# A change to a kernel

A Trainium2 kernel in raw Bass. Each change is traced through the code before it is run; then its result is given, and at the end why.

## The inputs

From the reference program:

~~~python
D_MODEL = 1024
BATCH = 1
SEQ = 512
DEPTH = 1
CHUNK = 64
EPS = 1e-6
POOL_WINDOWS = (2, 4, 8, 16)
POOL_WIDTH = D_MODEL
POOL_GROUP = POOL_WIDTH // len(POOL_WINDOWS)
LRU_WIDTH = D_MODEL
LRU_BLOCKS = 16
LRU_BLOCK = LRU_WIDTH // LRU_BLOCKS
CONV_WIDTH = 4
LRU_C = 8.0
SB_HEADS = 8
SB_HEAD_DIM = 128
SB_WIDTH = SB_HEADS * SB_HEAD_DIM
Q_BLOCK = 128
N_BRANCH = 3
IN_COLS = POOL_WIDTH + LRU_WIDTH + 3 * SB_WIDTH + N_BRANCH * D_MODEL
D_FF = ((8 * D_MODEL + 3 * 256 - 1) // (3 * 256)) * 256
DEPTH_2 = 2
ROPE_THETA = 10000.0
NORM_EPS = 1e-6
F32 = jnp.float32
SSM_HEAD_DIM = 64
SSM_HEADS = D_MODEL // SSM_HEAD_DIM
SSM_INNER = SSM_HEADS * SSM_HEAD_DIM
SSM_STATE = 128
SSM_GROUPS = 2
SSM_CONV_CH = SSM_INNER + 2 * SSM_GROUPS * SSM_STATE
DIFF_HEAD_DIM = 64
DIFF_HEADS = D_MODEL // (2 * DIFF_HEAD_DIM)
DIFF_WIDTH = DIFF_HEADS * 2 * DIFF_HEAD_DIM
EVEN_SIZES = (SSM_INNER, SSM_CONV_CH, SSM_HEADS, DIFF_WIDTH, DIFF_WIDTH, DIFF_WIDTH)
S5_WIDTH = D_MODEL // 2
def setup_inputs(seed=0):
    out = dict(first_inputs(seed))
    for name, value in second_inputs(seed + 1).items():
        if name != "x":
            out[name + "_2"] = value
    return out
def setup_inputs(seed=0):
    import zlib
    import numpy as np
    out = dict(_drawn_inputs(seed))
    spreads = {}
    factors = {'norm_mix': 2.905,
     'b_gate': 8.0,
     'b_rg': 8.0,
     'b_ig': 8.0,
     'q_norm': 8.0,
     'k_norm': 8.0,
     'norm_ffn': 3.538,
     'norm_mix_2': 6.0,
     'ev_conv_b_2': 21.839,
     'ev_d_skip_2': 200.0,
     'ev_gate_norm_2': 32.447,
     'ev_subln_2': 36.679,
     'od_lam_re_2': 64.0,
     'od_lam_im_2': 42.28,
     'od_log_step_2': 49.848,
     'od_b_re_2': 60.496,
     'od_b_im_2': 56.696,
     'od_c_re_2': 59.36,
     'od_c_im_2': 57.288,
     'od_d_skip_2': 49.288,
     'od_b_glu_2': 200.0,
     'od_q_norm_2': 47.436,
     'od_kv_norm_2': 47.797,
     'norm_ffn_2': 7.887,
     'norm_final_2': 191.746}
    for name, (base, spread) in spreads.items():
        noise = np.random.default_rng([zlib.crc32(name.encode()), seed]).standard_normal(out[name].shape)
        drawn = base * np.exp(spread * noise) if base else spread * noise
        out[name] = jnp.asarray(drawn.astype(out[name].dtype))
    for name, factor in factors.items():
        out[name] = (out[name] * factor).astype(out[name].dtype)
    return out
~~~

## The kernel

This version passes the check below. Parts that the changes do not touch are left out, as marked.

~~~python
from contextlib import ExitStack
from itertools import chain
import numpy as np
import concourse.bass as bass
from concourse import mybir
F32 = mybir.dt.float32
F32R = mybir.dt.float32r
I32 = mybir.dt.int32
ALU = mybir.AluOpType
ACT = mybir.ActivationFunctionType
AX = mybir.AxisListType
P = 128
S = 512
D = 1024
KT = D // P
# ... lines 16 to 22 left out
NS = 5
# ... lines 24 to 59 left out
    + tiles_of("od_in") + tiles_of("uq") + tiles_of("uk") + tiles_of("uv") + tiles_of("glu")
# ... lines 61 to 83 left out
def last_panel(name, t=-1):
    return PARTS[name, t % STAGE[name][0]][-1][0]
# ... lines 86 to 100 left out
TAPS = 4
CH = S // TAPS
# ... lines 103 to 127 left out
TWO_PI = 2.0 * np.pi
ONE_TURN = float(np.nextafter(np.float32(TWO_PI), np.float32(0)))
# ... lines 130 to 132 left out
MAGIC = 1.5 * 2.0**23
# ... lines 134 to 172 left out
        self.eng, self.sem, self.count = eng, sem, 0
# ... lines 174 to 178 left out
    for _ in range(n):
# ... lines 180 to 182 left out
    ends, at = [], 0
# ... lines 184 to 186 left out
    done, at = {}, 0
# ... lines 188 to 194 left out
def build(nc, xt, weights, vectors, late, consts, masks, w_gates, positions, out):
    ctx = ExitStack()
    with ctx:
        def sb(name, shape, dt=F32):
            return ctx.enter_context(nc.sbuf_tensor(name, shape, dt))
        def sem(name):
            return ctx.enter_context(nc.semaphore(name))
        X = sb("X", [P, KT, S])
# ... lines 203 to 209 left out
        T = sb("T", [P, 4, S])
        ACC = sb("ACC", [P, S])[:]
        SQ = sb("SQ", [P, S])[:]
        R = sb("R", [P, S])[:]
        small = sb("small", [P, 256])
        cols = sb("cols", [P, 24])
        RT = cols[:, 0:4]
# ... lines 217 to 226 left out
        ps = ctx.enter_context(nc.psum_tensor("ps", [P, 8, S], F32))
        def vec(name, i=0, n=1):
            at = VCOL[name][0] + i
            return V_[:, at:at + n]
        def con(name, rows=slice(0, P)):
            at, n = CCOL[name]
            return C_[rows, at:at + n]
        def mask(name):
            at, n = MCOL[name]
            return CR[:, at:at + n]
# ... lines 237 to 244 left out
        def area(at, *shape):
            n = int(np.prod(shape))
            assert at + n <= ARENA, (at, n)
            return shaped(A[:, at:at + n], shape)
        def rounded(at, n=S):
# ... lines 250 to 253 left out
        def parts_at(hi, lo, step_hi=S, step_lo=S):
# ... lines 255 to 258 left out
        VN = area(8192, 2, ST, S)
# ... lines 260 to 267 left out
        SQH = [area(XC_AT, S), area(XC_AT + S, S)]
# ... lines 269 to 285 left out
        XDT = area(XDT_AT, ST, D)
        TRI = [0, 512, 896, 1152, 1280]
        GM = area(GM_AT, 2, TRI[4])
        CS = area(CS_AT, TRI[4])
# ... lines 290 to 296 left out
        VD = [area(at + 4 * S, ST, 2 * P) for at in QV_AT]
        COS, SIN = area(27648, S), area(28160, S)
        POS, ANG, ANG2 = area(24576, S), area(25088, S), area(25600, S)
        EX = area(18432, 4, S)
# ... lines 301 to 305 left out
        OD = area(0, 10, S)
        GS = area(0, 4, S)
        UU = area(5120, 16, CH)
        DIRECT = area(7168, 16, TAPS, 32)
        BW_AT = 9216
        BW = area(BW_AT, 2, 16, P)
# ... lines 312 to 317 stand in the diff
        RQ = area(19968, S)
        LATE_ = area(22528, NL)
        QR = area(22528, 2, S)
        BB = area(24240, 2, 16, TAPS, 16)
# ... lines 322 to 328 stand in the diff
        YC = parts_at(13312, 13312 + 2048)
        YD = parts_at(5120, 7168)
        def h_tile(i):
            return H32[:, i // 8, i % 8, :]
        def four(t):
            return t.rearrange("p (q k) -> p q k", q=4)
        def by_tap(t):
# ... lines 336 to 348 stand in the diff
            at = LCOL[name][0] + i
            return LATE_[:, at:at + n]
        DTN = small[:, 64:128].rearrange("p (t h) -> p t h", t=ST)
# ... lines 352 to 359 stand in the diff
        w_hi_ready = [sem(f"w_hi_ready{i}") for i in range(NS)]
        w_ready = [sem(f"w_ready{i}") for i in range(NS)]
# ... lines 362 to 370 left out
        s_small, s_od = sem("small_ready"), sem("od_ready")
# ... lines 372 to 393 left out
        s_ang, s_sin = sem("angles_ready"), sem("sines_ready")
        s_qc, s_vd, s_rot, s_rotf, s_roped = (sem("qk_copied"), sem("v_copied"), sem("rotated"), sem("rotated_read"),
                                              sem("roped"))
        s_sc, s_mx, s_ex, s_pn, s_tr, s_pt, s_dv, s_osq, s_os, s_orms, s_or, s_osp, s_og, s_yb = (
# ... lines 398 to 400 left out
        s_s5p, s_s5a, s_s5t, s_s5w, s_bu, s_buf, s_tab, s_tabx, s_hs, s_ys, s_s5z = (
            sem("s5_params"), sem("s5_params_act"), sem("s5_turned"), sem("s5_in_weights"), sem("bu_ready"),
            sem("bu_read"), sem("table_angles"), sem("tables_ready"), sem("scans_ready"), sem("s5_out_ready"),
            sem("s5_zeroed"))
        s_s5b, s_s5c, s_tapped, s_direct, s_hre, s_him = (
# ... lines 406 to 412 stand in the diff
        block = ctx.enter_context(nc.Block())
        def r(ap):
# ... lines 415 to 437 left out
        def _(sp):
            def panel(p):
                if p >= NS:
                    sp.wait_ge(gemm_done, p - NS + 1)
                src = weights[PSTART[p]:PSTART[p] + P * PSIZE[p]].rearrange("(p c) -> p c", p=P)
                sp.dma_start(w_raw[:, p % NS, 0:PSIZE[p]], src).then_inc(w_loaded[p % NS], 16)
# ... lines 444 to 476 stand in the diff
            sp.wait_ge(s_out, 16 * KT)
        @block.gpsimd
        def _(pool):
            state = {"lo": 0}
            def lo_to(end):
                for p in range(state["lo"], min(end, PANELS)):
                    n = PSIZE[p] // 2
                    pool.wait_ge(w_hi_ready[p % NS], p // NS + 1)
                    for c in (slice(0, n), slice(n, 2 * n)):
                        sub = nc.gpsimd.tensor_tensor(w_lo[:, p % NS, c], w_raw[:, p % NS, c],
                                                      w_hi[:, p % NS, c].bitcast(F32), ALU.subtract)
                    sub.then_inc(w_ready[p % NS], 1)
                state["lo"] = max(state["lo"], end)
            lo_to(last_panel("down2") + 3)
            pool.wait_ge(gemm_done, last_panel("down2") + 1)
            for at, n in ((BW_AT, 4096), (13312, 5120)):
# ... lines 493 to 508 stand in the diff
                    pool.wait_ge(s_ys, s - 1)
                h_im = S5H[s % 2][1]
                nc.gpsimd.tensor_tensor(h_im, g_re, sn, ALU.mult)
                nc.gpsimd.tensor_tensor(S5T[1], g_im, cs, ALU.mult).then_inc(s_him, 1)
# ... lines 513 to 516 left out
        def _(pe):
            mm_ = nc.tensor.matmul
            def units(tile, x, arrive=None):
# ... lines 520 to 523 left out
                for p, k0, n in PARTS[tile]:
                    pe.wait_ge(w_ready[p % NS], p // NS + 1)
                    for k in range(k0, k0 + n):
# ... lines 527 to 532 left out
                        mm = mm_(ps[:, bank, :], r(wl), xh, start=False, stop=(k == kt - 1))
                        if k == k0 + n - 1:
                            mm.then_inc(gemm_done, 1)
                        yield
            def token_units(tile, x):
                kt = PARTS[tile][-1][1] + PARTS[tile][-1][2]
                for bank, use in USE[tile]:
                    if use:
                        pe.wait_ge(bank_free[bank], use)
                for q in range(ST):
                    o = ps[:, USE[tile][q // 2][0], 256 * (q % 2):256 * (q % 2) + 256]
                    for p, k0, n in PARTS[tile]:
                        pe.wait_ge(w_ready[p % NS], p // NS + 1)
                        for k in range(k0, k0 + n):
                            c = slice(256 * (k - k0), 256 * (k - k0) + 256)
                            wh, wl = w_hi[:, p % NS, c], w_lo[:, p % NS, c]
                            xh, xl = r(x[0](k)[:, P * q:P * q + P]), r(x[1](k)[:, P * q:P * q + P])
                            mm_(o, xh, r(wh), start=(k == 0), stop=False)
                            mm_(o, xh, r(wl), start=False, stop=False)
                            mm = mm_(o, xl, r(wh), start=False, stop=(k == kt - 1))
                            if q == ST - 1 and k == k0 + n - 1:
                                mm.then_inc(gemm_done, 1)
                            if k % 2:
                                yield
            def tile(name, t, x, arrive=None):
                for _ in units((name, t), x, arrive):
                    pass
# ... lines 560 to 562 left out
            def norm_cols(n, bank=6):
                pe.wait_ge(s_acc, NORM[n] + 1)
                for b in range(ST):
                    mm = mm_(ps[:, bank, b:b + 1], ACC[:, P * b:P * b + P], con("ones")[:, 0:1], start=True, stop=True)
                mm.then_inc(s_ncol, 1)
            def norm_spread(n, bank=7, rt=RT):
# ... lines 569 to 571 left out
                for b in range(ST):
                    mm = mm_(ps[:, bank, P * b:P * b + P], rt[:, b:b + 1].to_broadcast([P, P]), con("ident"),
                             start=True, stop=True)
                mm.then_inc(s_nspread, 1)
            def head_sums(i):
# ... lines 577 to 581 left out
                mm.then_inc(s_hnmm, 1)
            def head_spread(i):
# ... lines 584 to 590 left out
                mm.then_inc(s_hnb, 1)
# ... lines 592 to 825 left out
            def value_sums(head):
# ... lines 827 to 835 left out
                mm.then_inc(s_dv, 1)
            def square_sum(head):
# ... lines 838 to 841 left out
                mm.then_inc(s_os, 1)
            def root_spread(head):
# ... lines 844 to 847 left out
                mm.then_inc(s_osp, 1)
            def attend_diff(fill):
                scores(0)
                for c in range(32):
# ... lines 852 to 860 left out
                    for kb in range(i + 1):
                        mm = nc.tensor.transpose(ps[:, 6, P * kb:P * kb + P], EX[:, 2 * (c % 2), P * kb:P * kb + P],
                                                 con("ident"))
                    mm.then_inc(s_tr, 1)
# ... lines 865 to 890 left out
            tile("od_in", 2, HX)
            norm_spread("mix3")
            for t in (3, 4, 5):
                tile("od_in", t, HX)
            pe.wait_ge(s_s5b, 1)
            pe.wait_ge(s_s5c, 1)
            skip = LCOL["skip"][0]
            mm_(ps[:, 4, :], con("ident", slice(96, 128)), LATE_[96:128, skip:skip + S], start=True, stop=False)
            for t in range(16):
                for c in range(2):
                    mm = mm_(ps[:, 4, 32 * t:32 * t + 32], BW[:, c, t, :], C0[:, c, t, :], start=False,
                             stop=(t == 15 and c == 1))
            mm.then_inc(s_tapped, 1)
            def turn_b(b):
# ... lines 905 to 908 left out
                for q in range(4):
                    n = 4 * b + q
                    mm = nc.tensor.transpose(ps[:, 5 - b % 2, P * q:P * q + P], BW[:, n // 16, n % 16, :], con("ident"))
                mm.then_inc(s_s5t, 1)
            tile("od_in", 6, HX)
            for b in range(4):
                turn_b(b)
            tile("od_in", 7, HX)
# ... lines 917 to 919 left out
            tile("od_in", 8, HX)
            norm_spread("cq")
            tile("od_in", 9, HX)
            norm_cols("ckv")
            norm_spread("ckv")
# ... lines 925 to 931 stand in the diff
                                 UU[:, 4 * s + q, :], start=True, stop=True)
                mm.then_inc(s_bu, 1)
            def outputs_of(s):
                h_re, h_im = S5H[s % 2]
                if s:
                    pe.wait_ge(s_gelu, s)
                pe.wait_ge(s_hre, s + 1)
                pe.wait_ge(s_him, 2 * s + 2)
                for q in range(4):
# ... lines 941 to 943 left out
                    mm = mm_(ps[:, 2, at + 1:at + CH], CW[:, 1, t, :], h_im[:, at:at + CH - 1], start=False, stop=True)
                mm.then_inc(s_ys, 1)
            def rotate_mla(i):
                if i:
                    pe.wait_ge(s_rotf, 16 + i)
                    pe.wait_ge(s_qc, 16 + i)
                else:
# ... lines 951 to 956 stand in the diff
            inputs_of(0)
# ... lines 958 to 961 left out
            for t in range(3):
                tile("uq", t, QC)
            pe.wait_ge(s_s5c, 2)
# ... lines 965 to 1002 stand in the diff
                        mm = mm_(ps[64 * a:64 * a + 64, 3, P * kb:S], VM[:, kb, 64 * h:64 * h + 64],
                                 probs_mla(pair, a)[:, kb, P * kb:S], start=(kb == 0), stop=(kb == 3))
                mm.then_inc(s_dv, 1)
            def fill_mla():
                pe.wait_ge(s_yg, 4)
                for t in range(4):
                    yield from units(("glu", t), YG)
                pe.wait_ge(s_yc, 4)
                for t in range(8):
                    yield from units(("out3a", t), YC)
            for b in range(2):
# ... lines 1014 to 1019 stand in the diff
                pair, i = divmod(s, 4)
                n = MLA_FILL[s]
# ... lines 1022 to 1027 stand in the diff
                    pe.wait_ge(s_pt, 32 + s)
                for a in range(2):
                    for kb in range(i + 1):
                        mm = nc.tensor.transpose(ps[:, 6 + a, P * kb:P * kb + P], T[:, 2 * (s % 2) + a, P * kb:P * kb + P],
                                                 con("ident"))
                mm.then_inc(s_tr, 1)
# ... lines 1034 to 1044 left out
        def _(act):
# ... lines 1046 to 1048 left out
            def hi_to(end):
                for p in range(state["hi"], min(end, PANELS)):
                    act.wait_ge(w_loaded[p % NS], 16 * (p // NS + 1))
                    nc.scalar.copy(w_hi[:, p % NS, 0:PSIZE[p]], w_raw[:, p % NS, 0:PSIZE[p]]
                                   ).then_inc(w_hi_ready[p % NS], 1)
                state["hi"] = max(state["hi"], end)
            def finished(name, t):
                hi_to(last_panel(name, t) + 4)
                act.wait_ge(gemm_done, last_panel(name, t) + 1)
# ... lines 1058 to 1064 left out
            def root(n, bank=6):
                act.wait_ge(s_ncol, NORM[n] + 1)
                A_(ROOT, ps[:, bank, 0:4], ACT.Sqrt, bias=con("eps"), scale=1.0 / NORMS[NORM[n]][2]).then_inc(s_root, 1)
            def x_squares(name, n):
                for t in range(8):
                    hi_to(last_panel(name, t) + 4)
# ... lines 1071 to 1083 stand in the diff
            act.wait_ge(s_con, 16)
            def copy_qk(half, t):
                name = ("qk_a", "qk_b")[half]
                i, (bank, _) = 8 * half + t, USE[name, t][0]
# ... lines 1088 to 1091 left out
            def copy_rows(tile, dst, ready, rms=True):
                for q in range(ST):
                    bank = USE[tile][q // 2][0]
                    link(A_(dst(q), ps[:, bank, 256 * (q % 2):256 * (q % 2) + 256], ACT.Copy,
                            scale=RT[:, q:q + 1] if rms else 1.0))
                    if q % 2:
                        act.sem_inc(bank_free[bank], 1)
                act.sem_inc(ready, 1)
# ... lines 1100 to 1106 left out
            A_(HS, small[:, 96:128], ACT.Sqrt, bias=con("eps"), scale=1.0 / P).then_inc(s_hnrms, 1)
# ... lines 1108 to 1111 left out
            def log_terms(c):
# ... lines 1113 to 1118 left out
                A_(t, t, ACT.Ln, bias=1.0).then_inc(s_l, 1)
            def attend(half, beside):
# ... lines 1121 to 1124 left out
                for c in range(first, end):
# ... lines 1126 to 1133 left out
                    A_(WT[:, TRIK[j]:TRIK[j] + w], T[:, 2 + c % 2, 0:w], ACT.Exp).then_inc(s_w, 1)
            def beside_a(s):
# ... lines 1136 to 1142 left out
                if s == 12:
                    act.wait_ge(s_hnq, 2)
                    A_(HS, small[:, 96:128], ACT.Sqrt, bias=con("eps"), scale=1.0 / P).then_inc(s_hnrms, 1)
# ... lines 1146 to 1158 left out
            def gate_sigmoid(i, t):
# ... lines 1160 to 1162 left out
                A_(T[:, q, :], T[:, q, :], ACT.Sigmoid, bias=vec("b_gate", 8 * i + t)).then_inc(s_sig, 1)
                hi_to(last_panel(f"gate{i}", t) + 5)
            def lru_acts(j):
# ... lines 1166 to 1179 left out
                for t, q in pair:
                    A_(T[:, 2 + q, :], T[:, 2 + q, :], ACT.Sqrt, scale=-1.0).then_inc(s_lsq, 1)
# ... lines 1182 to 1257 left out
            for s in range(32):
# ... lines 1259 to 1262 left out
                for a in range(2):
                    act.wait_ge(s_seg, 2 * s + a + 1)
                    A_(T[:, 2 * (s % 2) + a, 0:w], ps[:, 4 + a, 0:w], ACT.Exp,
                       bias=CN[:, i, 2 * pair + a:2 * pair + a + 1]).then_inc(s_e, 1)
# ... lines 1267 to 1276 left out
            def exponentials(c):
# ... lines 1278 to 1281 left out
                for a in range(2):
                    b = 50 + 4 * (c % 2) + a
                    link(A_(EX[:, 2 * (c % 2) + a, 0:w], ps[:, 4 + a, 0:w], ACT.Exp,
                            scale=0.125, bias=small[:, b:b + 1], accum_out=small[:, b + 2:b + 3]))
                    act.sem_inc(s_ex, 1)
# ... lines 1287 to 1296 left out
            def head_root(head):
                act.wait_ge(s_os, head + 1)
                A_(cols[:, 12:16], ps[:, 7, 0:4], ACT.Sqrt, bias=con("eps"), scale=1.0 / P).then_inc(s_orms, 1)
# ... lines 1300 to 1320 left out
            def s5_scales(j):
# ... lines 1322 to 1325 left out
                if j == 4:
                    act.wait_ge(s_s5p, 1)
                    link(A_(s5[:, 1], s5[:, 1], ACT.Exp))
                    link(A_(s5[:, 3], s5[:, 2], ACT.Sin))
                    link(A_(s5[:, 4], s5[:, 2], ACT.Sin, scale=0.5))
                    act.sem_inc(s_s5a, 1)
            ffn(2, "mix3", s5_scales)
# ... lines 1333 to 1354 stand in the diff
                for c, name in enumerate(("c_re", "c_im")):
                    spread = A_(C0[rows, c, :, 16 * half:16 * half + 16], col(name)[rows], ACT.Copy, scale=(1.0, -1.0)[c])
            spread.then_inc(s_s5c, 1)
            for half in range(2):
                rows = slice(64 * half, 64 * half + 64)
                for c in range(2):
# ... lines 1361 to 1371 stand in the diff
            for t in range(4, 7):
# ... lines 1373 to 1382 stand in the diff
                hi_to(last_panel("od_in", t) + 4)
                act.wait_ge(s_od, t + 1)
# ... lines 1385 to 1391 stand in the diff
                finished(name, t)
                dst = KN[:, t, :] if name == "uk" else QR[:, t, :] if t < 2 else QN[:, t - 2, :]
                link(nc.scalar.copy(dst, ps[:, bank, :]))
                act.sem_inc(bank_free[bank], 1)
                if name == "uq" and t < 2:
                    act.sem_inc(s_qc, 1)
                hi_to(last_panel(name, t) + 5)
# ... lines 1399 to 1424 stand in the diff
                act.wait_ge(s_mx, 32 + s + 1)
                if s >= 2:
# ... lines 1427 to 1433 stand in the diff
                for name, t in DONE_MLA.get(s, []):
                    hi_to(last_panel(name, t) + 5)
                    if name == "glu":
                        bank = USE[name, t][0][0]
# ... lines 1438 to 1444 stand in the diff
            for s in range(16):
                pair, i = divmod(s, 4)
# ... lines 1447 to 1452 stand in the diff
                for a in range(2):
                    copied = nc.scalar.copy(probs_mla(pair, a)[:, 0:i + 1, P * i:P * i + P],
# ... lines 1455 to 1461 left out
        def _(dve):
# ... lines 1463 to 1468 left out
            def split(dst, k, src, s):
                hi, lo = dst[0](k), dst[1](k)
                link(v.tensor_copy(hi, src))
                link(v.tensor_tensor(lo, src, hi.bitcast(F32), ALU.subtract))
                dve.sem_inc(s, 1)
            def scaled(dst, k, src, gain, s):
                hi, lo = dst[0](k), dst[1](k)
                link(v.tensor_scalar(hi, src, gain, None, ALU.mult))
                link(v.scalar_tensor_tensor(lo, src, gain, hi.bitcast(F32), ALU.mult, ALU.subtract))
                dve.sem_inc(s, 1)
            def add_square(n, k):
                dve.wait_ge(s_sq, SQ_BASE[n] + k + 1)
                link(v.tensor_tensor(ACC, ACC, SQ, ALU.add))
                dve.sem_inc(s_sqadd, 1)
                if k == NORMS[NORM[n]][1] - 1:
                    dve.sem_inc(s_acc, 1)
# ... lines 1485 to 1521 left out
            def log1p(out_, e, t, t2):
                for _ in log1p_steps(out_, e, t, t2):
# ... lines 1524 to 1533 stand in the diff
            log1p(small[:, 16:24], small[:, 8:16], small[:, 32:40], small[:, 40:48])
            link(v.tensor_scalar(small[:, 0:8], vec("lru_lambda", 0, 8), -1.0, 0.0, ALU.mult, ALU.max))
# ... lines 1536 to 1569 left out
            def keep(c):
# ... lines 1571 to 1582 left out
                v.tensor_tensor(sp_[:, 0:P], sp_[:, 0:P], con("causal01"), ALU.mult).then_inc(s_sp, 1)
# ... lines 1584 to 2002 left out
            def od(t):
                scaled_out("od_in", t, OD[:, t, :])
                dve.sem_inc(s_od, 1)
# ... lines 2006 to 2019 stand in the diff
                link(v.tensor_copy(hi, src))
                link(v.tensor_tensor(lo, src, hi.bitcast(F32), ALU.subtract))
# ... lines 2022 to 2025 left out
            for half in range(2):
                rows = slice(64 * half, 64 * half + 64)
                for c in range(2):
                    link(v.tensor_copy(BW[rows, c].rearrange("p t (j h n) -> p t j h n", j=TAPS, h=2)[:, :, :, half, :],
                                       BB[rows, c]))
            dve.sem_inc(s_s5b, 1)
            od_taps(2)
# ... lines 2033 to 2040 stand in the diff
            dve.wait_ge(s_tapped, 1)
            def tapped(rows):
                return ps[rows, 4, :].rearrange("p (t c) -> p t c", t=16)
            link(v.tensor_copy(DIRECT[:, :, 3, :], tapped(slice(0, P))))
            for i in range(3):
                for j in range(i + 1):
                    lag = 3 - i + j
                    link(v.tensor_copy(DIRECT[32 * j:32 * j + 32, :, i, :], tapped(slice(32 * lag, 32 * lag + 32))))
            dve.sem_inc(s_direct, 1)
            od(6)
# ... lines 2051 to 2056 stand in the diff
            copy_rms("cq", RQ)
            add_square("ckv", 1)
# ... lines 2059 to 2065 left out
            def rope_mla(i):
# ... lines 2067 to 2070 left out
                dve.sem_inc(s_rotf, 1)
# ... lines 2072 to 2074 left out
            def recurrence(s):
# ... lines 2076 to 2097 left out
                link(v.tensor_tensor(h_re, g_re, cs_, ALU.mult))
                link(v.tensor_tensor(tmp, g_im, sn_, ALU.mult))
# ... lines 2100 to 2115 stand in the diff
                split_gelu(m)
            def mla_maxima(s):
                b = 50 + 4 * (s % 2)
                for a in range(2):
                    dve.wait_ge(s_sc, 64 + 2 * s + a + 1)
                    link(v.tensor_reduce(small[:, b + a:b + a + 1], ps[:, 4 + a, 0:P * (s % 4) + P], AX.X, ALU.max))
                v.tensor_scalar(small[:, b:b + 2], small[:, b:b + 2], -96.0 ** -0.5, None, ALU.mult).then_inc(s_mx, 1)
            def mla_tile(pair):
                dve.wait_ge(s_dv, 8 + pair + 1)
                split(YD, pair, ps[:, 3, :], s_ym)
# ... lines 2126 to 2137 stand in the diff
                link(v.tensor_tensor(X[:, t, :], X[:, t, :], ps[:, bank, :], ALU.add))
                dve.sem_inc(bank_free[bank], 1)
# ... lines 2140 to 2149 left out
            for s in range(16):
# ... lines 2151 to 2153 left out
                dve.wait_ge(s_ex, 64 + 2 * s + 2)
# ... lines 2155 to 2173 left out
def pack(inputs):
# ... lines 2175 to 2178 left out
    def padded(w, heads, width, at, to=P):
# ... lines 2180 to 2183 left out
    uq = f["od_w_uq_2"][0].reshape(384, 8, 96)
    uq_nope, uq_rope = uq[:, :, :64].reshape(384, 512), uq[:, :, 64:].reshape(384, 256)
    ukv = f["od_w_ukv_2"][0].reshape(256, 8, 128)
    uk = np.ascontiguousarray(ukv[:, :, :64]).reshape(256, 512)
    uv = np.ascontiguousarray(ukv[:, :, 64:]).reshape(256, 512)
# ... lines 2189 to 2223 left out
        for at in (0, 32, 64):
# ... lines 2225 to 2239 left out
        "b_glu": tiles(f["od_b_glu_2"]), "od_q_norm": tiles(f["od_q_norm_2"]),
# ... lines 2241 to 2246 left out
    for row in range(32):
# ... lines 2248 to 2253 left out
        "time": np.tile(np.arange(0, S, TAPS, dtype=np.float32), (P, 1)), "skip": skip.reshape(P, 512),
# ... lines 2255 to 2280 left out
~~~

## The check

Each version is built for the chip and then run in the instruction-level simulator with its race detector on. The run must end, and the outputs must be finite and agree with the reference within bounds. A version can fail by a data race, a semaphore race, a deadlock, NaN or inf, wrong values, a read of memory that it has not written, or a refusal by the build. The simulator fills memory that was never written with NaN and refuses most reads of bytes that still belong to an earlier tile.

## Change 1, to the kernel above

~~~diff
--- before.py
+++ after.py
@@ -312,6 +312,8 @@
         CW = area(13312, 2, 16, P)
         C0 = area(17408, 2, 16, 32)
         SG = [area(17408, S), area(17920, S)]
+        POWERS = area(28336, 21, 16)
+        HALF_B = POWERS[:, 16, 0:4]
         KN = area(18432, 4, S)
         COSM, SINM = area(20480, S), area(20992, S)
         POSM, ANGM, ANGM2 = area(21504, S), area(22016, S), area(19968, S)
@@ -322,7 +324,6 @@
         CC = area(26288, 2, 16, TAPS, 16)
         QN = area(24240, 4, S)
         VM = area(26288, ST, S)
-        POWERS = area(28336, 21, 16)
         QC = (lambda k: rounded(18432 + S * k)), (lambda k: rounded(S * (4 + k)))
         KC = (lambda k: rounded(21504 + S * k)), (lambda k: rounded(S * (7 + k)))
         YG = parts_at(BW_AT, BW_AT + 2048)
@@ -336,13 +337,15 @@
             return t.rearrange("p (i k) -> p k i", i=TAPS)
         def in_time(t):
             return t.rearrange("p (k i) -> p k i", i=TAPS)
-        TURN, WHOLE = T[:, 2, :], T[:, 3, :]
-        SINES = [[T[:, 0, :], T[:, 1, :]]] + [[h_tile(2 * i), h_tile(2 * i + 1)] for i in range(3)]
+        TURNS = [area(26288 + S * s, S) for s in range(4)]
+        WHOLES = [area(24240 + S * s, S) for s in range(4)]
+        SINES = [[T[:, 0, :], T[:, 1, :]], [T[:, 2, :], T[:, 3, :]], [h_tile(0), h_tile(1)], [h_tile(2), h_tile(3)]]
         S5X = [h_tile(6), h_tile(7)]
         S5G = [h_tile(8), h_tile(9)]
         S5H = [[h_tile(10 + 2 * i), h_tile(11 + 2 * i)] for i in range(2)]
         S5T = [h_tile(14), h_tile(15)]
         S5_BANKS = (4, 6)
+        MLA_BANKS = (4, 5, 2)
         def probs_mla(pair, a):
             return H32[:, pair % 2, 4 * a:4 * a + 4, :]
         def lvec(name, i=0, n=1):
@@ -352,8 +355,7 @@
         CN = small[:, 128:192].rearrange("p (t h) -> p t h", t=ST)
         HS = small[:, 64:96]
         s5 = small[:, 64:256].rearrange("p (a b) -> p a b", a=12)
-        s_moved = [sem(f"quarter_moved{i}") for i in range(4)]
-        X_MOVED, U_MOVED, GELU_MOVED = 16, 16 + 256, 16 + 512
+        s_xin = [sem(f"x_loaded{i}") for i in range(4)]
         s_vec, s_con, s_msk, s_late, s_gw, s_pos = (sem("vectors_loaded"), sem("consts_loaded"), sem("masks_loaded"), sem("late_loaded"),
                                              sem("gate_w_loaded"), sem("positions_loaded"))
         w_loaded = [sem(f"w_loaded{i}") for i in range(NS)]
@@ -406,7 +408,7 @@
             sem("b_spread"), sem("c_spread"), sem("taps_ready"), sem("direct_ready"), sem("states_re_ready"),
             sem("states_im_ready"))
         s_yc = sem("y_s5_ready")
-        s_turn, s_whole, s_gelu = sem("turns_ready"), sem("whole_turns_ready"), sem("gelu_ready")
+        s_turn, s_gelu, s_regrouped, s_gs = sem("turns_ready"), sem("gelu_ready"), sem("s5_regrouped"), sem("s5_copied")
         s_yg, s_gsig, s_ym, s_mq = sem("glu_in_ready"), sem("glu_gate_ready"), sem("y_odd_ready"), sem("latents_ready")
         s_vm = sem("v_mla_ready")
         s_fin, s_out = sem("final_ready"), sem("out_stored")
@@ -444,33 +446,15 @@
             def x_part(i):
                 sp.dma_start(X[:, 2 * i:2 * i + 2, :],
                              xt[2 * P * i:2 * P * i + 2 * P, :].rearrange("(k p) s -> p k s", p=P)
-                             ).then_inc(s_moved[i], 16)
+                             ).then_inc(s_xin[i], 16)
+            panel(0)
             x_part(0)
-            panel(0)
             panel(1)
             x_part(1)
             x_part(2)
             x_part(3)
-            def u_by_tap(m):
-                sp.wait_ge(s_od, m + 1)
-                for q in range(4):
-                    for j in range(TAPS):
-                        sp.dma_start(UU[32 * j:32 * j + 32, 4 * m + q, :], OD[32 * q:32 * q + 32, m, CH * j:CH * j + CH]
-                                     ).then_inc(s_moved[m], 16)
-            def gelu_by_channel(m):
-                sp.wait_ge(s_gelu, m + 1)
-                for q in range(4):
-                    for i in range(TAPS):
-                        sp.dma_start(GS[32 * q:32 * q + 32, m, CH * i:CH * i + CH], UU[32 * i:32 * i + 32, 4 * m + q, :]
-                                     ).then_inc(s_moved[m], 16)
-            gelu_after = (("uq", 2), ("uq", 5), ("uk", 3), ("uv", 1))
             for p in range(2, PANELS):
                 panel(p)
-                for m in range(4):
-                    if p == last_panel("od_in", m) + NS:
-                        u_by_tap(m)
-                    if p == last_panel(*gelu_after[m]) + NS:
-                        gelu_by_channel(m)
             for k in range(KT):
                 sp.wait_ge(s_fin, k + 1)
                 sp.dma_start(out[P * k:P * k + P, :], area(S * k, S)).then_inc(s_out, 16)
@@ -493,16 +477,9 @@
                 nc.gpsimd.memset(A[:, at:at + n], 0.0).then_inc(s_s5z, 1)
                 lo_to(state["lo"] + 1)
             nc.gpsimd.memset(A[:, 7168:7168 + 2048], 0.0).then_inc(s_s5z, 1)
-            lo_to(last_panel("od_in", 4))
-            def fractions(s):
-                pool.wait_ge(s_whole, s + 1)
-                nc.gpsimd.tensor_tensor(TURN, TURN, WHOLE, ALU.subtract).then_inc(s_tab, 1)
-            fractions(0)
             lo_to(last_panel("od_in") + 3)
             for s in range(4):
                 (sn, cs), (g_re, g_im) = SINES[s], S5G
-                if s < 3:
-                    fractions(s + 1)
                 lo_to(last_panel(("uq", "uq", "uk", "uv")[s], (1, 4, 2, 1)[s]) + 3)
                 pool.wait_ge(s_hs, s + 1)
                 if s >= 2:
@@ -925,7 +902,7 @@
             def inputs_of(s):
                 if s >= 2:
                     pe.wait_ge(s_buf, s - 1)
-                pe.wait_ge(s_moved[s], U_MOVED)
+                pe.wait_ge(s_od, s + 1)
                 for c in range(2):
                     for q in range(4):
                         mm = mm_(ps[:, S5_BANKS[s % 2] + c, CH * q:CH * q + CH], BW[:, c, 4 * s + q, :],
@@ -951,6 +928,19 @@
                     pe.wait_ge(s_od, 10)
                 mm_(ps[:, 3, :], con("rot32"), QR[:, i - 1, :] if i else OD[:, 9, :], start=True, stop=True
                     ).then_inc(s_rot, 1)
+            def regroup(m):
+                pe.wait_ge(s_gelu, m + 1)
+                if m:
+                    pe.wait_ge(s_yg, m)
+                    pe.wait_ge(s_gs, m)
+                else:
+                    pe.wait_ge(s_rotf, 16 + 3)
+                for i in range(TAPS):
+                    for q in range(4):
+                        rows = slice(32 * i, 32 * i + 32)
+                        mm = mm_(ps[32 * q:32 * q + 32, 3, CH * i:CH * i + CH], con("ident", rows)[:, rows],
+                                 UU[rows, 4 * m + q, :], start=True, stop=True)
+                mm.then_inc(s_regrouped, 1)
             for b in range(4):
                 pe.wait_ge(bank_free[b], uses_through(b, "od_in"))
             pe.wait_ge(s_s5w, 8)
@@ -965,38 +955,49 @@
             outputs_of(0)
             inputs_of(2)
             rotate_mla(1)
-            for t in range(3, 6):
-                tile("uq", t, QC)
+            tile("uq", 3, QC)
+            tile("uq", 4, QC)
             rotate_mla(2)
+            tile("uq", 5, QC)
             outputs_of(1)
             inputs_of(3)
             pe.wait_ge(s_mq, 5)
-            for t in range(4):
-                tile("uk", t, KC)
+            tile("uk", 0, KC)
+            tile("uk", 1, KC)
+            regroup(0)
+            tile("uk", 2, KC)
+            tile("uk", 3, KC)
             outputs_of(2)
-            for i in range(2):
-                for _ in token_units(("uv", i), KC):
-                    pass
+            for _ in token_units(("uv", 0), KC):
+                pass
+            regroup(1)
+            for _ in token_units(("uv", 1), KC):
+                pass
             outputs_of(3)
+            regroup(2)
             def mla_scores(s):
                 pair, i = divmod(s, 4)
                 w = P * i + P
+                banks = [MLA_BANKS[(2 * s + a) % 3] for a in range(2)]
                 if s:
-                    pe.wait_ge(s_ex, 64 + 2 * s)
+                    pe.wait_ge(s_ex, 64 + 2 * s - 1)
                 for a in range(2):
                     rows = slice(64 * a, 64 * a + 64)
-                    mm_(ps[:, 4 + a, 0:w], QN[rows, pair, P * i:P * i + P], KN[rows, pair, 0:w], start=True, stop=False)
+                    mm_(ps[:, banks[a], 0:w], QN[rows, pair, P * i:P * i + P], KN[rows, pair, 0:w], start=True, stop=False)
                 for a in range(2):
                     h = 2 * pair + a
                     rows = slice(32 * (h % 4), 32 * (h % 4) + 32)
-                    mm_(ps[:, 4 + a, 0:w], QR[rows, h // 4, P * i:P * i + P], OD[rows, 9, 0:w], start=False, stop=False)
+                    mm_(ps[:, banks[a], 0:w], QR[rows, h // 4, P * i:P * i + P], OD[rows, 9, 0:w], start=False, stop=False)
                 for a in range(2):
-                    mm_(ps[:, 4 + a, P * i:w], mask("ident"), mask("neg_chunk"), start=False, stop=True
+                    mm_(ps[:, banks[a], P * i:w], mask("ident"), mask("neg_chunk"), start=False, stop=True
                         ).then_inc(s_sc, 1)
             def mla_values(pair):
                 pe.wait_ge(s_pt, 32 + 4 * pair + 4)
                 if pair:
                     pe.wait_ge(s_og, 8 + pair)
+                else:
+                    pe.wait_ge(s_yg, 4)
+                    pe.wait_ge(s_gs, 4)
                 for kb in range(4):
                     for a in range(2):
                         h = 2 * pair + a
@@ -1014,6 +1015,7 @@
                 pe.wait_ge(bank_free[b], uses_through(b, "uv"))
             pe.wait_ge(s_vm, 2)
             pe.wait_ge(s_roped, 16 + 3)
+            pe.wait_ge(s_gelu, 4)
             fill = fill_mla()
             mla_scores(0)
             for s in range(16):
@@ -1022,6 +1024,8 @@
                 run(fill, n // 2)
                 if s + 1 < 16:
                     mla_scores(s + 1)
+                if s == 0:
+                    regroup(3)
                 run(fill, n - n // 2)
                 pe.wait_ge(s_pn, 32 + s + 1)
                 if s:
@@ -1071,13 +1075,14 @@
                     act.wait_ge(s_x, X_BASE[name] + t + 1)
                     square(n, t, X[:, t, :])
             act.dma_start(V_[:], vectors).then_inc(s_vec, 16)
+            hi_to(2)
             act.dma_start(C_[:], consts).then_inc(s_con, 16)
             act.dma_start(MASKS32, masks).then_inc(s_msk, 16)
-            hi_to(2)
             for k in range(KT):
-                act.wait_ge(s_moved[k // 2], X_MOVED)
+                act.wait_ge(s_xin[k // 2], 16)
                 square("mix", k, X[:, k, :])
-            hi_to(4)
+                if k == 1:
+                    hi_to(NS)
             act.wait_ge(s_vec, 16)
             link(A_(small[:, 0:8], vec("lru_lambda", 0, 8), ACT.Abs))
             A_(small[:, 8:16], small[:, 0:8], ACT.Exp, scale=-1.0).then_inc(s_small, 1)
@@ -1333,22 +1338,16 @@
             act.dma_start(POSM.bitcast(I32), positions.to_broadcast([P, S])).then_inc(s_pos, 16)
             hi_to(last_panel("od_in", 1) + 4)
             root("mix3")
-            def turns(s):
-                for q in range(4):
-                    turn = A_(TURN[:, CH * q:CH * q + CH], lvec("time", 0, CH), ACT.Copy,
-                              scale=s5[:, 2, 4 * s + q:4 * s + q + 1])
-                turn.then_inc(s_turn, 1)
             def sines(s):
                 sn, cs = SINES[s]
                 act.wait_ge(s_tab, s + 1)
-                A_(sn, TURN, ACT.Sin, scale=ONE_TURN)
-                link(A_(cs, TURN, ACT.Sin, scale=ONE_TURN / 2))
+                A_(sn, TURNS[s], ACT.Sin, scale=ONE_TURN)
+                link(A_(cs, TURNS[s], ACT.Sin, scale=ONE_TURN / 2))
                 link(A_(cs, cs, ACT.Square))
                 A_(cs, cs, ACT.Identity, scale=-2.0, bias=con("ones")[:, 0:1]).then_inc(s_tabx, 1)
             def col(name):
                 return lvec(name, 0, 256).rearrange("p (t c) -> p t c", t=16)
             act.wait_ge(s_s5p, 2)
-            turns(0)
             act.wait_ge(s_s5z, 2)
             for half in range(2):
                 rows = slice(64 * half, 64 * half + 64)
@@ -1361,11 +1360,12 @@
                     spread = nc.scalar.copy(CW[rows, c].rearrange("p t (i h n) -> p t i h n", i=TAPS, h=2)[:, :, :, half, :],
                                             CC[rows, c])
             spread.then_inc(s_s5c, 1)
+            act.wait_ge(s_s5c, 2)
+            for t in range(16):
+                turn = A_(TURNS[t // 4][:, CH * (t % 4):CH * (t % 4) + CH], lvec("time", 0, CH), ACT.Copy,
+                          scale=s5[:, 2, t:t + 1])
+            turn.then_inc(s_turn, 1)
             hi_to(last_panel("od_in", 4) + 4)
-            act.wait_ge(s_ang, 2)
-            link(A_(SINM, ANGM, ACT.Sin))
-            A_(COSM, ANGM, ACT.Sin, scale=0.5).then_inc(s_sin, 1)
-            sines(0)
             def copy_b(b):
                 act.wait_ge(s_s5t, b + 1)
                 nc.scalar.copy(A[:, BW_AT + 512 * b:BW_AT + 512 * b + 512], ps[:, 5 - b % 2, :]).then_inc(s_s5w, 1)
@@ -1373,10 +1373,16 @@
                 hi_to(last_panel("od_in", t) + 4)
                 act.wait_ge(s_od, t + 1)
                 square("cq", t - 4, OD[:, t, :])
+            hi_to(last_panel("od_in", 6) + 5)
+            act.wait_ge(s_ang, 2)
+            link(A_(SINM, ANGM, ACT.Sin))
+            A_(COSM, ANGM, ACT.Sin, scale=0.5).then_inc(s_sin, 1)
+            sines(0)
             for b in range(4):
                 copy_b(b)
             hi_to(last_panel("od_in", 7) + 4)
             root("cq")
+            sines(1)
             for b in range(4, 8):
                 copy_b(b)
             for t in range(7, 9):
@@ -1385,7 +1391,6 @@
                 square("ckv", t - 7, OD[:, t, :])
             hi_to(last_panel("od_in", 9) + 4)
             root("ckv")
-            turns(1)
             hi_to(last_panel("od_in") + 5)
             def latent(name, t):
                 bank = USE[name, t][0][0]
@@ -1399,26 +1404,34 @@
             def gelu(s):
                 act.wait_ge(s_ys, s + 1)
                 A_(UU[:, 4 * s:4 * s + 4, :], four(ps[:, 2, :]), ACT.Gelu_apprx_tanh).then_inc(s_gelu, 1)
+            def halve(m):
+                act.wait_ge(s_regrouped, m + 1)
+                A_(in_time(GS[:, m, :]), by_tap(ps[:, 3, :]), ACT.Copy, scale=0.5).then_inc(s_gs, 1)
+            def values(i):
+                finished("uv", i)
+                copy_rows(("uv", i), lambda q: VM[:, q, 256 * i:256 * i + 256], s_vm, False)
             act.wait_ge(gemm_done, last_panel("od_in") + 1)
-            sines(1)
-            turns(2)
+            sines(2)
             latent("uq", 0)
+            sines(3)
             latent("uq", 1)
-            sines(2)
-            turns(3)
             latent("uq", 2)
-            sines(3)
             gelu(0)
             for t in range(3, 6):
                 latent("uq", t)
             gelu(1)
-            for t in range(4):
-                latent("uk", t)
+            latent("uk", 0)
+            latent("uk", 1)
+            halve(0)
+            latent("uk", 2)
+            latent("uk", 3)
             gelu(2)
-            for i in range(2):
-                finished("uv", i)
-                copy_rows(("uv", i), lambda q: VM[:, q, 256 * i:256 * i + 256], s_vm, False)
+            values(0)
+            halve(1)
+            values(1)
             gelu(3)
+            halve(2)
+            nc.scalar.preload_act_table_set("exp_and_others")
             hi_to(last_panel("uv") + 5)
             def mla_exponentials(s):
                 w = P * (s % 4) + P
@@ -1427,7 +1440,7 @@
                     act.wait_ge(s_tr, 32 + s - 1)
                 for a in range(2):
                     b = 50 + 4 * (s % 2) + a
-                    link(A_(T[:, 2 * (s % 2) + a, 0:w], ps[:, 4 + a, 0:w], ACT.Exp, scale=96.0 ** -0.5,
+                    link(A_(T[:, 2 * (s % 2) + a, 0:w], ps[:, MLA_BANKS[(2 * s + a) % 3], 0:w], ACT.Exp, scale=96.0 ** -0.5,
                             bias=small[:, b:b + 1], accum_out=small[:, b + 2:b + 3]))
                     act.sem_inc(s_ex, 1)
             def beside_mla(s):
@@ -1438,7 +1451,7 @@
                         finished(name, t)
                         if t >= 2:
                             act.wait_ge(s_yc, t - 1)
-                        link(A_(SG[t % 2], ps[:, bank, :], ACT.Sigmoid, bias=vec("b_glu", t)))
+                        link(A_(SG[t % 2], ps[:, bank, :], ACT.Tanh, scale=0.5, bias=HALF_B[:, t:t + 1]))
                         act.sem_inc(bank_free[bank], 1)
                         act.sem_inc(s_gsig, 1)
             mla_exponentials(0)
@@ -1447,6 +1460,8 @@
                 beside_mla(s - 1)
                 if s + 1 < 16:
                     mla_exponentials(s + 1)
+                if s == 0:
+                    halve(3)
                 act.wait_ge(s_tr, 32 + s + 1)
                 if pair >= 2 and i == 0:
                     act.wait_ge(s_dv, 8 + pair - 1)
@@ -1524,10 +1539,10 @@
                     pass
             dve.wait_ge(s_vec, 16)
             for k in range(KT):
-                dve.wait_ge(s_moved[k // 2], X_MOVED)
+                dve.wait_ge(s_xin[k // 2], 16)
                 scaled(HX, k, X[:, k, :], vec("norm_mix", k), s_h)
-                if k:
-                    add_square("mix", k)
+            for k in range(1, KT):
+                add_square("mix", k)
             link(v.memset(UP[:, :, 0:PAD], 0.0))
             link(v.memset(U[:, :, 0:PAD], 0.0))
             dve.wait_ge(s_small, 1)
@@ -2006,14 +2021,18 @@
             def od_taps(t):
                 done("od_in", t)
                 bank = bank_of("od_in", t)
-                link(v.tensor_tensor(OD[:, t, :].rearrange("p (j k) -> p j k", j=TAPS),
-                                     ps[:, bank, :].rearrange("p (k j) -> p j k", j=TAPS),
-                                     R.rearrange("p (k j) -> p j k", j=TAPS), ALU.mult))
+                for q in range(4):
+                    rows = slice(32 * q, 32 * q + 32)
+                    for j in range(TAPS):
+                        move = v.tensor_tensor(UU[32 * j:32 * j + 32, 4 * t + q, :],
+                                               ps[rows, bank, :].rearrange("p (k j) -> p j k", j=TAPS)[:, j, :],
+                                               R[rows, :].rearrange("p (k j) -> p j k", j=TAPS)[:, j, :], ALU.mult)
+                link(move)
                 dve.sem_inc(bank_free[bank], 1)
                 dve.sem_inc(s_od, 1)
-            def whole(s):
-                dve.wait_ge(s_turn, s + 1)
-                v.tensor_scalar(WHOLE, TURN, MAGIC, MAGIC, ALU.add, ALU.subtract).then_inc(s_whole, 1)
+            def fractions(s):
+                link(v.tensor_scalar(WHOLES[s], TURNS[s], MAGIC, MAGIC, ALU.add, ALU.subtract))
+                v.tensor_tensor(TURNS[s], TURNS[s], WHOLES[s], ALU.subtract).then_inc(s_tab, 1)
             def latents(dst, k, src, gain, root):
                 hi, lo = dst[0](k), dst[1](k)
                 link(v.scalar_tensor_tensor(src, src, gain, root, ALU.mult, ALU.mult))
@@ -2033,8 +2052,10 @@
             angles(POSM, con("freq32"), ANGM, ANGM2, 32)
             dve.sem_inc(s_ang, 1)
             od_taps(3)
-            whole(0)
+            dve.wait_ge(s_turn, 1)
+            fractions(0)
             od(4)
+            fractions(1)
             od(5)
             add_square("cq", 1)
             dve.wait_ge(s_s5z, 3)
@@ -2051,6 +2072,9 @@
             add_square("cq", 2)
             dve.wait_ge(s_sin, 2)
             cosine(COSM)
+            fractions(2)
+            fractions(3)
+            link(v.tensor_scalar(HALF_B, vec("b_glu", 0, 4), 0.5, None, ALU.mult))
             od(7)
             rms("cq")
             od(8)
@@ -2100,16 +2124,13 @@
                 link(v.tensor_tensor(h_re, h_re, tmp, ALU.subtract))
                 dve.sem_inc(s_hre, 1)
             def split_gelu(m):
-                dve.wait_ge(s_moved[m], GELU_MOVED)
+                dve.wait_ge(s_regrouped, m + 1)
                 hi, lo = YG[0](m), YG[1](m)
-                link(v.tensor_copy(in_time(hi), by_tap(GS[:, m, :])))
-                link(v.tensor_tensor(in_time(lo), by_tap(GS[:, m, :]), in_time(hi.bitcast(F32)), ALU.subtract))
+                link(v.tensor_copy(in_time(hi), by_tap(ps[:, 3, :])))
+                link(v.tensor_tensor(in_time(lo), by_tap(ps[:, 3, :]), in_time(hi.bitcast(F32)), ALU.subtract))
                 dve.sem_inc(s_yg, 1)
-            whole(1)
             for s in range(4):
                 recurrence(s)
-                if s < 2:
-                    whole(s + 2)
                 if s < 3:
                     rope_mla(s)
             for m in range(3):
@@ -2126,12 +2147,9 @@
                 dve.sem_inc(s_og, 1)
             def glu_out(t):
                 dve.wait_ge(s_gsig, t + 1)
-                gs = by_tap(GS[:, t, :])
-                link(v.tensor_tensor(gs, gs, in_time(SG[t % 2]), ALU.mult))
-                hi, lo = YC[0](t), YC[1](t)
-                link(v.tensor_copy(in_time(hi), gs))
-                link(v.tensor_tensor(in_time(lo), gs, in_time(hi.bitcast(F32)), ALU.subtract))
-                dve.sem_inc(s_yc, 1)
+                dve.wait_ge(s_gs, t + 1)
+                link(v.scalar_tensor_tensor(GS[:, t, :], SG[t % 2], 1.0, GS[:, t, :], ALU.add, ALU.mult))
+                split(YC, t, GS[:, t, :], s_yc)
             def add_s5(t):
                 done("out3a", t)
                 bank = bank_of("out3a", t)
~~~

### Trace

**Step 1. Hunks in order.**
- `POWERS` is defined earlier at the same address 28336; `HALF_B` is its row 16.
- `TURNS` at 26288 and `WHOLES` at 24240 replace T[2] and T[3]; `SINES` is redistributed; `MLA_BANKS = (4, 5, 2)` is new.
- `s_moved` becomes `s_xin`; `s_whole` goes; `s_regrouped` and `s_gs` arrive.
- SP: panel(0) goes before x_part(0); both shuffling DMAs go.
- Pool: `fractions` goes.
- PE: `inputs_of` waits `s_od`; `regroup` uses bank 3; uq/uk/uv are interleaved; `mla_scores` uses rotating banks and waits one exponential fewer; `mla_values(0)` has two more waits.
- ACT: earlier `hi_to`; turns in one pass; sines moved; `halve`; exponential bank index; Tanh for Sigmoid.
- DVE: squares added after all `scaled`; `od_taps` writes UU directly; `fractions`; `HALF_B`; `split_gelu` reads PSUM; `glu_out` rewritten.

**Step 2. Start-up.** Can the first loops lock? ACT runs squares 0 and 1, then `hi_to(NS)`, which needs panels 0 to 4. SP's `if p >= NS` spares those any wait, so they load. DVE runs eight `scaled` on `s_xin` alone, then `add_square`. Any hold on ACT's later squares for the adds is released once `scaled` ends, and `scaled` waits for nothing of ACT's. No cycle.

**Step 3. TURNS, WHOLES, HALF_B.** TURNS spans 26288 to 28336, exactly CC. ACT reads CC into CW, increments `s_s5c`, then runs `act.wait_ge(s_s5c, 2)` before writing TURNS. WHOLES spans 24240 to 26288, exactly BB, last shown read by DVE's linked BW copies, with `fractions` later on DVE. The next owners are VM and QN. QN is first written by `latent("uq", 2)`, after `sines(3)` has waited `s_tab` 4, so all four fractions are over. VM is written later on ACT, behind the linked sines. HALF_B is at 28336 + 256, past VM's end at 28336; DVE writes it before `od(7)` and ACT reads it at the glu tiles. These ranges hold.

**Step 4. SINES.** T[2], T[3] are written by `sines(1)` after `s_tab` 2. h_tiles 0 to 3 are written after `act.wait_ge(gemm_done, last_panel("od_in") + 1)`. The MLA exponentials reuse T after `gelu(3)`, which waited `s_ys` 4; `outputs_of(3)` waited `s_him` 8, so Pool's reads of the tables are over too.

**Step 5. od_taps.** Each tensor_tensor has one PSUM input and one SBUF input, both on rows 32q, and writes UU rows 32j. For t=0, q=1, j=2: PSUM rows 32 to 63, every fourth column from 2, into UU[64:96, 1, :], 128 elements each. That is one PSUM tensor input, which the Trainium skill's PSUM page allows. Only the last move is linked, but that page calls VectorE strict FIFO, and `s_od` follows it. The PE wait `s_od, s + 1` matches the order of increments.

**Step 6. regroup.** Block (i, q) multiplies a 32×32 identity block on rows 32i by UU[rows, 4m+q] into bank 3, rows 32q, columns 128i. The tile positions are legal multiples of 32. Does an accumulation get cut? Each matmul starts and stops alone, so a cleared bit harms nothing. One hardware concern remains: row tiles i=0 and i=1 both write quadrant q of bank 3 three matmuls apart, and the Trainium skill's PSUM page warns about different row tiles in one bank. Whether the simulator checks this is not shown.

Order of waits: regroup(0) needs `s_rotf` 19, given after recurrence(2), whose inputs_of(2) precedes it on PE. regroup(1) needs `s_yg` 1, after recurrence(3), fed by inputs_of(3) before uk. regroup(2) needs `s_gelu` 3, `s_yg` 2 and `s_gs` 2; ACT reaches halve(1) before gelu(3). These advance. regroup(3) sits in s=0 after `mla_scores(1)`; the call of `split_gelu(3)` and the value of `MLA_FILL[0]` are left out, so a cycle there can be neither shown nor excluded.

**Step 7. Score banks, PE against ACT.** Score number n = 2s+a goes to bank `MLA_BANKS[n % 3]`.
- s=0: banks 4, 5.
- s=1: banks 2, 4.
- s=2: banks 5, 2.
- s=3: banks 4, 5.
- s=15: numbers 30, 31: banks 4, 5.

`mla_scores(s)` waits `s_ex` ≥ 64 + 2s − 1, meaning numbers 0 to 2s−2 have been exponentiated. Number 2s+1 reuses the bank of 2s−2, and 2s that of 2s−3. The count fits, and ACT reads the same index. Bank 2's former reader, gelu, is covered by `pe.wait_ge(s_gelu, 4)`.

**Step 8. The third reader of those banks.** DVE takes the maxima. `mla_maxima`, which lies between hunks and is therefore unchanged, has `ps[:, 4 + a, 0:P * (s % 4) + P]` after `dve.wait_ge(s_sc, 64 + 2 * s + a + 1)`. Does it still name the right bank?
- s=0: banks 4, 5 for scores in 4, 5. Right.
- s=1, a=0: it waits 67 and reads bank 4, but number 2 is in bank 2. Bank 4 belongs to number 3, whose increment is 68.
- s=1, a=1: it waits 68 and reads bank 5, which still holds number 1.

So two of the three places moved and one did not.

**Step 9. Is that read ordered?** In `mla_scores(1)` the final loop issues number 2's mask matmul into bank 2, incrementing `s_sc` to 67, then number 3's mask matmul into bank 4, columns 128 to 255, giving 68. DVE, released at 67, reads bank 4 columns 0 to 255 with a=0. Nothing orders that read against the mask write to the same bytes: the write's own increment is 68, and DVE has waited for neither it nor a later TensorE increment. This is a TensorE write beside a VectorE read in one bank and on the same quadrants, which the Trainium skill's PSUM page gives as a collision. It recurs whenever a=0's `4 + a` is the bank of number 2s+1, that is for s = 1, 4, 7 and so on.

**Step 10. Values.** The bias would also be a maximum of other scores. A softmax tolerates a wrong shift until the exponential overflows or vanishes, so values may or may not break. That comes at the exponentials after `s_mx` 34, later than the race.

**Step 11. Weighing.** The unordered access at s=1 follows from printed lines and does not depend on a schedule, since no wait closes it. The possible deadlock around `split_gelu(3)` rests on unseen lines, and the wrong shift comes after the race. The forecast is a data race in PSUM bank 4, between number 3's mask matmul and the first maximum of `mla_maxima(1)`.

Verdict before the run: it fails with a data race (chance of passing: 6 in 100).

### Result

The version failed with a data race.

~~~text
PsumBankConflict: PSUM bank conflict (core 0): PE WRITE(ps) and the earlier PE WRITE(ps) both use PSUM bank 3, partitions 0-31, and nothing orders them: the earlier instruction is PE instruction #8743 and engine PE is only synchronized with PE instructions through #8710. PSUM collision: two Tensor Engine matmuls from different row tiles (stationary operands at SBUF partitions 0 and 32, tiling mode 32x32) write the same PSUM bank quadrant (partitions 0-31 and 0-31) without ordering. The PE array runs different row tiles of one tiling mode concurrently; on trn2 this is NRT error 1004 (PSUM_COLLISION) at 4 or more fp32 columns per matmul and silently wrong sums at 1-2 columns.
Prior Instruction I-12359 :  PE Matmult wait:S[rotated_read]>=19 out=[dt.float32@ps_set+1536:[[4096, 32], [1, 128]]] in=[dt.float32@A_set+5120:[[28672, 32], [1, 128]], dt.float32@C__set:[[835, 32], [1, 32]]] start_tensor_calc=True stop_tensor_calc=True tile_size=(32, 32) tile_position=(0, 0) 
Current Instruction I-12363 :  PE Matmult out=[dt.float32@ps_set+1664:[[4096, 32], [1, 128]]] in=[dt.float32@A_set+922624:[[28672, 32], [1, 128]], dt.float32@C__set+26752:[[835, 32], [1, 32]]] start_tensor_calc=True stop_tensor_calc=True tile_size=(32, 32) tile_position=(32, 0) 
~~~

## Trying a fix

Step 6 raised it: I-12359 (`i=0`, SBUF row 0) and I-12363 (`i=1`, row 32) write bank 3, partitions 0-31, unordered. Full-height operands leave one row tile. Step 8's `mla_maxima` and the unordered bank-3 reads of `halve` and `split_gelu` need mending too.

~~~diff
--- before.py
+++ after.py
@@ -939,6 +939,6 @@
                     for q in range(4):
                         rows = slice(32 * i, 32 * i + 32)
-                        mm = mm_(ps[32 * q:32 * q + 32, 3, CH * i:CH * i + CH], con("ident", rows)[:, rows],
-                                 UU[rows, 4 * m + q, :], start=True, stop=True)
+                        mm = mm_(ps[32 * q:32 * q + 32, 3, CH * i:CH * i + CH], con("ident")[:, rows],
+                                 UU[:, 4 * m + q, :], start=True, stop=True)
                 mm.then_inc(s_regrouped, 1)
             for b in range(4):
@@ -1407,4 +1407,5 @@
             def halve(m):
                 act.wait_ge(s_regrouped, m + 1)
+                act.wait_ge(s_yg, m + 1)
                 A_(in_time(GS[:, m, :]), by_tap(ps[:, 3, :]), ACT.Copy, scale=0.5).then_inc(s_gs, 1)
             def values(i):
@@ -2140,5 +2141,5 @@
                 for a in range(2):
                     dve.wait_ge(s_sc, 64 + 2 * s + a + 1)
-                    link(v.tensor_reduce(small[:, b + a:b + a + 1], ps[:, 4 + a, 0:P * (s % 4) + P], AX.X, ALU.max))
+                    link(v.tensor_reduce(small[:, b + a:b + a + 1], ps[:, MLA_BANKS[(2 * s + a) % 3], 0:P * (s % 4) + P], AX.X, ALU.max))
                 v.tensor_scalar(small[:, b:b + 2], small[:, b:b + 2], -96.0 ** -0.5, None, ALU.mult).then_inc(s_mx, 1)
             def mla_tile(pair):
~~~

With 128 rows, the identity columns 32i to 32i+31 select the same rows of UU, and the other products are zero because `gelu` fills every row. Only column tiles remain, in separate quadrants. The maxima follow the scores' bank, and `halve` reads after `split_gelu`. The new wait holds ACT at `halve(0)` until `recurrence(3)` ends; the printed panel counts likely allow that. The unseen place of `split_gelu(3)` and `MLA_FILL[0]` could still bring a deadlock. Chance of passing: 64 in 100.

The patched version passed the check.

The passing run confirms the full-height `regroup`; it was not run on a chip. The patch cures the fault. The wait on `s_yg` in `halve` and the hunk for `mla_maxima` had no run of their own. With `halve` behind `split_gelu`, `regroup`'s `pe.wait_ge(s_yg, m)` is now redundant. "the printed panel counts" is false: only the offsets in the `hi_to` and `lo_to` calls are printed, so that part was a guess, as the forecast's "likely" concedes.

## Why change 1 failed

The Trainium skill's PSUM page leaves the ordering of different row tiles in one bank to software, and the message applies it per quadrant: issue order and disjoint columns do not suffice. Before the change, DMAs regrouped through SBUF, so neither these matmuls nor the two bank 3 reads existed. A chip is at risk too: that page measured error 1004 at 4 or more fp32 columns, and counts read against read as a collision.

The trace in hindsight. The verdict came true by a wrong pair: steps 8 to 11 blamed `mla_maxima(1)`, but the run stopped earlier, in `regroup(0)`. The bank 4 race does follow from the printed lines; no run showed it, and the patched version removes it.

Step 6 held the real cause but set it aside. Its "three matmuls apart" is wrong: the pair is four apart, with three between. It also missed the ACT and DVE reads of bank 3. Step 2's "on `s_xin` alone" overlooks `dve.wait_ge(s_vec, 16)` before the loop, which waits for a DMA that ACT starts; ACT starts it before the printed start-up waits, so the conclusion stands. Step 11's "The forecast is a data race in PSUM bank 4" is false: the run reported bank 3.

The result settles step 6's doubt whether the simulator checks row tiles. The passing run settles the other doubt: the patched version keeps `regroup(3)` in its place and takes no wait away, and it ended, so the feared cycle around `split_gelu(3)` is not there.

To carry over. When a change adds matmuls on slices of fewer than 128 rows of the operands, list for each the row tile, output bank and quadrant: two different row tiles of one tiling mode writing one bank quadrant need real ordering, even with disjoint columns.
